# A change to a kernel

A Trainium2 kernel in raw Bass. Each change is traced through the code before it is run; then its result is given, and at the end why.

## The inputs

From the reference program:

~~~python
D_MODEL = 1024
BATCH = 1
SEQ = 256
DEPTH = 2
GRID_W = 64
CTX_LEN = 256
EPS = 1e-6
NEG_INF = -1e30
D_A = 1024
K_A = 3
N_HEADS = 8
N_KV = 2
HEAD_DIM = 128
GROUP = N_HEADS // N_KV
Q_W = N_HEADS * HEAD_DIM
KV_W = N_KV * HEAD_DIM
WINDOW = 128
BLOCK = 128
ROPE_THETA = 10000.0
D_C = 1024
K_C = 4
LRU_BLOCKS = 8
LRU_BS = D_C // LRU_BLOCKS
LRU_C = 8.0
D_D = 1024
K_D = 31
N_BRANCH = 4
D_FF = -(-8 * D_MODEL // (3 * 256)) * 256
SPLIT_SIZES = (D_A, D_A, D_A, Q_W, KV_W, KV_W, D_C, D_C, D_D, D_D, N_BRANCH * D_MODEL)
N_IN = 3 * D_A + Q_W + 2 * KV_W + 2 * D_C + 2 * D_D + N_BRANCH * D_MODEL
kernel_name = 'hybrid_parallel_dit_block'
_drawn_inputs = setup_inputs
def setup_inputs(seed: int = 0) -> dict:
    key = jax.random.key(seed)
    ks = iter(jax.random.split(key, 40))
    f32 = jnp.float32
    def nrm(shape, scale):
        return jax.random.normal(next(ks), shape, f32) * scale
    u = jax.random.uniform(next(ks), (DEPTH, 2, D_C), f32, 0.9, 0.999)
    s = u ** (1.0 / LRU_C)
    lam = jnp.log(s) - jnp.log1p(-s)
    return {
        'x': nrm((BATCH, SEQ, D_MODEL), 1.0),
        'c': nrm((BATCH, D_MODEL), 1.0),
        'ctx': nrm((BATCH, CTX_LEN, D_MODEL), 1.0),
        'c_ctx': nrm((D_MODEL,), 1.0),
        'w_mod': nrm((DEPTH, D_MODEL, 6 * D_MODEL), 0.5 * D_MODEL ** -0.5),
        'b_mod': nrm((DEPTH, 6 * D_MODEL), 0.02),
        'g_mix': 1.0 + nrm((DEPTH, D_MODEL), 0.02),
        'w_in': nrm((DEPTH, D_MODEL, N_IN), D_MODEL ** -0.5),
        'conv_a': nrm((DEPTH, K_A, D_A), K_A ** -0.5),
        'sink': nrm((DEPTH, N_HEADS), 0.5),
        'conv_c': nrm((DEPTH, K_C, D_C), K_C ** -0.5),
        'conv_c_b': nrm((DEPTH, D_C), 0.02),
        'lru_wa': nrm((DEPTH, 2, LRU_BLOCKS, LRU_BS, LRU_BS), LRU_BS ** -0.5),
        'lru_ba': nrm((DEPTH, 2, D_C), 0.02),
        'lru_wx': nrm((DEPTH, 2, LRU_BLOCKS, LRU_BS, LRU_BS), LRU_BS ** -0.5),
        'lru_bx': nrm((DEPTH, 2, D_C), 0.02),
        'lru_lam': lam,
        'conv_d': nrm((DEPTH, K_D, D_D), K_D ** -0.5),
        'conv_d_b': nrm((DEPTH, D_D), 0.02),
        'ln_d_g': 1.0 + nrm((DEPTH, D_D), 0.02),
        'ln_d_b': nrm((DEPTH, D_D), 0.02),
        'w_a_out': nrm((DEPTH, D_A, D_MODEL), D_A ** -0.5),
        'w_b_out': nrm((DEPTH, Q_W, D_MODEL), Q_W ** -0.5),
        'w_c_out': nrm((DEPTH, D_C, D_MODEL), D_C ** -0.5),
        'w_d_out': nrm((DEPTH, D_D, D_MODEL), D_D ** -0.5),
        'w_out': nrm((DEPTH, D_MODEL, D_MODEL), D_MODEL ** -0.5),
        'g_ffn': 1.0 + nrm((DEPTH, D_MODEL), 0.02),
        'w_ffn_in': nrm((DEPTH, D_MODEL, 2 * D_FF), D_MODEL ** -0.5),
        'w_ffn_out': nrm((DEPTH, D_FF, D_MODEL), D_FF ** -0.5),
        'g_final': 1.0 + nrm((D_MODEL,), 0.02),
    }
def setup_inputs(seed=0):
    import zlib
    import numpy as np
    out = dict(_drawn_inputs(seed))
    spreads = {}
    factors = {'g_mix': 3.714,
     'sink': 8.0,
     'lru_ba': 48.656,
     'lru_bx': 37.798,
     'conv_d_b': 38.489,
     'ln_d_g': 64.0,
     'ln_d_b': 64.0,
     'g_ffn': 7.502,
     'g_final': 8.419,
     'conv_c_b': 3.563}
    for name, (base, spread) in spreads.items():
        noise = np.random.default_rng([zlib.crc32(name.encode()), seed]).standard_normal(out[name].shape)
        drawn = base * np.exp(spread * noise) if base else spread * noise
        out[name] = jnp.asarray(drawn.astype(out[name].dtype))
    for name, factor in factors.items():
        out[name] = (out[name] * factor).astype(out[name].dtype)
    return out
~~~

## The kernel

This version passes the check below. Parts that the changes do not touch are left out, as marked.

~~~python
from contextlib import ExitStack
import numpy as np
import concourse.bass as bass
from concourse import mybir
P = 128
F32 = mybir.dt.float32
F32R = mybir.dt.float32r
ALU = mybir.AluOpType
ACT = mybir.ActivationFunctionType
AX = mybir.AxisListType
ds = bass.ds
DEPTH = 2
D = 1024
KC = D // P
NX = 256
NC = 256
NT = NX + NC
HEADS, KVH, HD = 8, 2, 128
# ... lines 19 to 22 left out
FF_PARTS = (8, 8, 6)
PAD = 15
SEG = NX + 2 * PAD
GW = 2 * SEG
UROW = NT + 4
SLAB = KC * 2 * P
HALF = SLAB // 2
SHORT = FF_PARTS[-1] * P
LAST_OUT = f"ff_out{len(FF_PARTS) - 1}"
# ... lines 32 to 40 left out
UNIT_BATCHES = [(0, 2), (2, 6), (6, 8), (8, 20)]
# ... lines 42 to 48 left out
def conv_taps(stage, n):
# ... lines 50 to 55 left out
    raise KeyError(stage)
POOL_WHOLE = ("c_in", "kv", "q", "d_in", "c_out", "b_out", "a_cu", "a_b", "w_out")
# ... lines 58 to 66 left out
    _at += _n
NPRM = _at
STAGES = [("c_in", 8), ("kv", 2), ("q", 4), ("d_in", 8), ("c_out", 8), ("b_out", 8), ("a_cu", 8), ("a_b", 4),
          ("a_out", 8), ("d_out", 8), ("w_out", 4)]
# ... lines 71 to 76 stand in the diff
    return sum(on_gpsimd(x, y, seqs) == gpsimd for x in range(KC) for y in range(seqs) if (x, y) <= (k, c))
def unit_vectors(w):
    return 2 if w < 12 else 1
def unit_sums(w, c):
    return sum(unit_vectors(x) for x in range(w)) + c + 1
def unit_column(w, c):
    at = 0
    for lo, hi in UNIT_BATCHES:
        both = [x for x in range(lo, hi) if unit_vectors(x) == 2]
        if lo <= w < hi:
            return at + 16 * (w - lo if c == 0 else hi - lo + w - lo)
        at += 16 * (hi - lo + len(both))
    raise KeyError(w)
def batch_columns(j):
    lo, hi = UNIT_BATCHES[j]
# ... lines 92 to 109 left out
def build(nc, stream, modw, lruw, xT, cT, prm, rope, consts, outT):
    with ExitStack() as ctx:
        def sb(name, n, dt=F32):
            return ctx.enter_context(nc.sbuf_tensor(name, [P, n], dt))
        def sb_and_rounded(name, n):
            at = (nc.sbuf_base + 31) // 32 * 32
# ... lines 116 to 149 stand in the diff
        IDENT, ONES, ROT = CST[:, 0:P], CST[:, P:2 * P], CST[:, 2 * P:3 * P]
        TRI = [CST[:, 3 * P:4 * P], CST[:, 4 * P:5 * P]]
        COS, SIN = ROPE[:, 0:NX], ROPE[:, NX:2 * NX]
        def tmp(i, a=0, b=NT):
            return TMP[:, i * NT + a:i * NT + b]
        KT = [tmp(0), tmp(1)]
        KH = [SR[:, t * NT:(t + 1) * NT] for t in range(2)]
        KL = [TMPR[:, t * NT:(t + 1) * NT] for t in range(2)]
# ... lines 158 to 160 left out
        PR = [tmp(4).rearrange("p (c t) -> p c t", c=2),
              G[:, 7 * GW:8 * GW].rearrange("p (c t) -> p c t", c=2)[:, :, PAD:PAD + NX]]
        PTH = [TMPR[:, (5 + u) * NT:(6 + u) * NT] for u in range(2)]
        PTL = [PADR[:, u * NT:(u + 1) * NT] for u in range(2)]
# ... lines 165 to 218 left out
        hi_done = [sem(f"hi_done{s}") for s in range(2)]
        lo_done = [[sem(f"lo_done{h}_{s}") for s in range(2)] for h in range(2)]
# ... lines 221 to 312 left out
        def all_out(e, l, stage):
            for s in range(2):
                e.wait_ge(slab_out[s], pair_base(l, stage) + 1)
        def read(e, l, stage):
            for s in range(2):
                e.wait_ge(tile_done[s], 2 * pair_base(l, stage))
        def out_of(e, l, stage, n):
            e.wait_ge(slab_out[n % 2], pair_base(l, stage) + n // 2 + 2)
# ... lines 321 to 329 left out
        def _(sp):
            def load(n, s, words=SLAB):
                sp.dma_start(RAW[:, s * SLAB:s * SLAB + words], slab_of(stream, n)[:, 0:words]).then_inc(raw_loaded[s], 16)
# ... lines 333 to 345 left out
            sp.dma_start(CIN[:, :], cT).then_inc(in_loaded, 16)
# ... lines 347 to 354 left out
            for l in range(DEPTH):
# ... lines 356 to 360 left out
                sp.dma_start(CD[:, :], lruw[l]).then_inc(lru_loaded, 16)
# ... lines 362 to 365 left out
                def weights(i, moved, words=SLAB):
                    for s in range(2):
                        for h in range(2):
                            sp.wait_ge(lo_done[h][s], i + 1)
                        load(2 * i + (2 + s + moved), s, words)
                def loads(first, end):
                    cuts = [pair_base(l, name) + x for name, x in (("d_in", -1), ("c_out", -1), ("b_out", -1), (LAST_OUT, -1), (LAST_OUT, 1))]
                    edges = [first] + [x for x in cuts if first < x < end] + [end]
                    for lo, hi in zip(edges, edges[1:]):
                        moved = 8 if cuts[0] <= lo < cuts[1] else -8 if cuts[1] <= lo < cuts[2] else 0
                        with sp.Fori(lo, hi) as i:
                            weights(i, moved, 2 * SHORT if lo == cuts[3] else SLAB)
# ... lines 378 to 386 left out
                loads(at, (l + 1) * LAYER_SLABS // 2 - (l == DEPTH - 1))
            for j in range(4):
                part = slice(j * KC // 4 * NX, (j + 1) * KC // 4 * NX)
                sp.wait_ge(fin_v, 1 + NX // P + (j + 1) * KC // 4)
                sp.dma_start(outT[:, part], CD[:, part]).then_inc(out_stored, 16)
# ... lines 392 to 401 stand in the diff
                    low(0, s, h)
            runs = [(0, 1, 0)]
            for l in range(DEPTH):
                for name, n in STAGES:
                    first, halves = pair_base(l, name) + 1, 0 if name == "c_in" else 2 if l == 0 or name in POOL_WHOLE else 1
                    if halves == runs[-1][2] and name != "ff_in0":
                        first = runs.pop()[0]
                    runs.append((first, pair_base(l, name) + 1 + n // 2, halves))
            runs[-1] = (runs[-1][0], DEPTH * LAYER_SLABS // 2, runs[-1][2])
            def norm_low(l, nm, c_all):
                for k in range(KC):
                    if nm == "n2" and l == 0 and k == KC - 1:
                        low(pair_base(0, "ff_in0") + 1, 0, 0)
                    for c in range(c_all):
                        if on_gpsimd(k, c, c_all):
                            pool.wait_ge(L[l][nm + "_a"].sem, KC + 1 + k * c_all + c + 1)
                            nh, nl = normed(nm)
                            nc.gpsimd.tensor_tensor(row(nl, k, NX, c * NX), row(S, k, NX, c * NX),
                                                    row(nh, k, NX, c * NX).bitcast(F32), ALU.subtract)\
                                .then_inc(L[l][nm + "_g"].sem, 1)
            ff_first = [pair_base(l, "ff_in0") for l in range(DEPTH)]
            for first, end, halves in [r for r in runs if r[2]]:
                if first - 1 in ff_first:
                    first += 1
                for l in range(DEPTH):
# ... lines 427 to 429 left out
                cuts = [pair_base(l, LAST_OUT) + x for l in range(DEPTH) for x in (0, 2)]
                edges = [first] + [x for x in cuts if first < x < end_of] + [end_of]
                for lo, hi in zip(edges, edges[1:]):
# ... lines 433 to 439 stand in the diff
                        low(end - 1, s, h)
                    norm_low(l, "n2", seqs_of(l))
                    for h in range(1 if l == 0 else 0, 2):
                        low(end, 0, h)
                    for h in range(2 if l == 0 else 1):
                        low(end, 1, h)
        @block.tensor
        def _(pe):
            def mm(out, lhs, rhs, start, stop):
                return nc.tensor.matmul(out, lhs, rhs, start=start, stop=stop)
            def begin(m, s, halves=2, free=1):
                for h in range(halves):
                    pe.wait_ge(lo_done[h][s], m + 1)
# ... lines 453 to 462 stand in the diff
                return mm(out, wl, row(zh, k, w, at), False, k == nk - 1)
# ... lines 464 to 470 stand in the diff
                if norm_lows(k, c_all - 1, c_all, True):
                    pe.wait_ge(L[l][nm + "_g"].sem, norm_lows(k, c_all - 1, c_all, True))
            def slab(m, s, ops, nk=KC, before=None, ready=None, order=(0, 1), halves=2, between=None, free=1):
                begin(m, s, halves, free)
                if ready is not None:
                    for k in range(nk):
                        norm_row_high(k, *ready)
                        if k == KC // 2 and halves == 1:
# ... lines 479 to 512 left out
            def stage(l, name, ops, nk=KC, before=None, pairs=None, ready=None):
                b = pair_base(l, name)
                first, end = pairs or (0, dict(STAGES)[name] // 2)
                def pair(i, start):
                    for s in range(2):
                        slab(i + b, s, ops, nk, before if start == 0 else None, ready if start == 0 and s == 0 else None,
                             halves=1)
# ... lines 520 to 573 left out
            def square_sums(l, nm, w, tiles_):
                for k in tiles_:
                    pe.wait_ge(L[l][nm + "_a"].sem if l < DEPTH else fin_a, k + 1)
# ... lines 577 to 590 left out
            def stage_and_sums(l, name, nk, before, after, nm, w, wo):
# ... lines 592 to 601 left out
                pe.wait_ge(L[after][nm + "_s"].sem if after < DEPTH else fin_s, KC - 3)
                token_sums(row(S, 0, w), w, True, False)
                square_sums(after, nm, w, range(KC - 2, KC)).then_inc(L[after][nm + "_p"].sem if after < DEPTH else fin_p, 1)
# ... lines 605 to 607 left out
                spread(L[after][nm + "_v"].sem if after < DEPTH else fin_v, w)\
                    .then_inc(L[after][nm + "_p"].sem if after < DEPTH else fin_p, 1)
# ... lines 610 to 646 left out
            first_mods(3)
            first_rows(4, range(1))
            first_columns(3)
            first_rows(4, range(1, 2))
# ... lines 651 to 656 stand in the diff
                    pe.wait_ge(a["mod_v"].sem, a["mod_v"].at(0, "m1"))
                b = pair_base(l, "c_in")
                def ru_rg(i, s, ready=None):
                    slab(i + b, s, [(H, NT), (H, W)], ready=ready, halves=1)
                def gates(n):
# ... lines 662 to 664 left out
                    for g in range(4):
                        last = mm(bank(4 + g), CD[:, n * NT + g * P:n * NT + (g + 1) * P], tmp(n % 2), True, True)
# ... lines 667 to 673 left out
                b = pair_base(l, "kv")
                slab(b, 0, [(H, NT), (H, NT)], halves=1)
                gates(KC - 1)
                begin(b, 1)
# ... lines 678 to 684 stand in the diff
                        last = mm(out, HL[:, h0:h0 + P], WH[:, w0:w0 + 2 * P], False, k == KC - 1)
                    if c % 2:
                        last.then_inc(tile_done[1], 1)
                units = 3 if l == 0 else 2
                dv, da, dp = a["di_v"], a["di_a"], a["di_p"]
                def scores(n, u, kv, s):
# ... lines 691 to 694 left out
                    if u < 2:
                        block = slice(u * P, (u + 1) * P)
# ... lines 697 to 769 left out
                stage(l, "c_out", [(H, W), (Z, W)], before=lambda k: pe.wait_ge(a["ci_l"].sem, k + 1), pairs=(0, 3))
# ... lines 771 to 773 left out
                stage(l, "b_out", [(H, W), (Z2 if l else Z, W)], before=lambda k: pe.wait_ge(a["bz_l"].sem, a["bz_l"].at(k, "z")))
# ... lines 775 to 777 left out
                stage(l, "a_out", [(H, W), (Z, W)], before=lambda k: pe.wait_ge(a["ab_v"].sem, a["ab_v"].at(k // 2, f"l{k % 2}")) if l else out_of(pe, l, "a_b", k // 2),
# ... lines 779 to 788 left out
                stage(l, "d_out", [(H, W), (Z, W)], before=lambda k: pe.wait_ge(a["ln_l"].sem, k + 1), pairs=(0, 3))
# ... lines 790 to 795 left out
                for f, nf in enumerate(FF_PARTS):
                    if f == 0:
# ... lines 798 to 800 left out
                        if l == 0:
                            slab(b + 1, 0, [(FH, W), (FH, W)], halves=1, free=0, between=lambda: pe.wait_ge(slab_out[0], b + 2))
                            slab(b + 1, 1, [(FH, W), (FH, W)], halves=1)
                        else:
                            slab(b + 1, 0, [(FH, W), (FH, W)], halves=1, free=0)
                            pe.wait_ge(a["fi0_v"].sem, a["fi0_v"].at(1, "z"))
                            slab(b + 1, 1, [(FH, W), (FH, W)], halves=1, free=0)
                    stage(l, f"ff_in{f}", [(FH, W), (FH, W)], pairs=(2, 4) if f == 0 else None)
                    if l == 0 and f in (0, 2):
                        unit_columns(2 if f == 0 else 3)
                    if f < len(FF_PARTS) - 1:
                        stage(l, f"ff_out{f}", [(FZ, W), (FZ, W)], nf, before=lambda k, f=f: out_of(pe, l, f"ff_in{f}", k))
                    else:
                        stage_and_sums(l, f"ff_out{f}", nf, lambda k, f=f: out_of(pe, l, f"ff_in{f}", k), l + 1, "n1", W, W)
        @block.scalar
# ... lines 816 to 826 stand in the diff
            def table(f):
                if warmed[0]:
                    act.wait_ge(table_set, warmed[0])
                fn(WARM[:, :], EPSC, f).then_inc(table_set, 1)
                warmed[0] += 1
            def mod_copy(q, u):
                act.wait_ge(mod_used[1], u + 1)
                fn(MROW[q % 2], bank(5 + q % 2, NX), ACT.Copy).then_inc(mod_copied, 1)
            def stage(l, name, body, some=None, rows_first=False, opening=None):
                b, pairs = pair_base(l, name), dict(STAGES)[name] // 2
                last = (l, name) == (DEPTH - 1, STAGES[-1][0])
                def one(i, s, more=True, high_first=True, half=HALF):
# ... lines 839 to 849 stand in the diff
                    opening(b)
                    one(0, 1)
                    lo = 1
                with act.Fori(lo, hi) as i:
                    for s in range(2):
                        one(i, s)
                if rows_first:
                    for s in range(2):
                        one(hi, s, high_first=s == 0, half=SHORT if b + pairs == pair_base(l, LAST_OUT) else HALF)
# ... lines 859 to 861 left out
            def norm_squares(l, nm, w, tiles_):
                for k in tiles_:
                    fn(row(S, k, w) if k else bank(7, w), row(X, k, w), ACT.Square)\
                        .then_inc(L[l][nm + "_a"].sem if l < DEPTH else fin_a, 1)
# ... lines 866 to 889 left out
            def unscaled_high(l, rows, shifts=False):
                a, vectors = L[l], range(seqs_of(l))
                if shifts:
                    act.wait_ge(a["mod_v"].sem, a["mod_v"].at(0, "a2" if l else "a3"))
                    for c in vectors:
                        fn(ushift(HH, c), shift_of(c), ACT.Copy).then_inc(a["un_h"].sem, 1)
# ... lines 896 to 937 left out
            fn(SG[:, :], CIN[:, :], ACT.Sigmoid).then_inc(sigmoid_c, 1)
# ... lines 939 to 953 left out
            for l in range(DEPTH):
# ... lines 955 to 967 left out
                def front(n):
                    s, m = n % 2, b + n // 2
                    act.wait_ge(tile_done[s], 2 * m + 1)
                    fn(padded(n, 2), seqs(bank(2 * s), 2), ACT.Copy).then_inc(fa.sem, 1)
# ... lines 972 to 996 left out
                def z_high(n):
                    act.wait_ge(a["ci_r"].sem, a["ci_r"].at(n, "y"))
                    fn(row(ZH, n, W), lru(n, 5, W), ACT.Copy).then_inc(a["ci_h"].sem, 1)
# ... lines 1000 to 1017 left out
                for t in range(2):
                    fn(KR[t], bank(t), ACT.Copy).then_inc(*((slab_out[0], 1) if t else (ks.sem, 1)))
# ... lines 1020 to 1026 left out
                swapped(CD[:, 4 * NT:6 * NT].rearrange("p (t n) -> p t n", t=2), 6).then_inc(ks.sem, 1)
                act.wait_ge(a["ci_l"].sem, KC - 1)
                tiles(b, 1)
                for t in range(2):
                    fn(row(SR, 4 + t), bank(2 + t), ACT.Copy).then_inc(ks.sem, 1)
# ... lines 1032 to 1034 left out
                for t in range(2):
                    fn(KT[t][:, NX:NT], KR[t][:, NX:NT], ACT.Copy).then_inc(ks.sem, 1)
                act.wait_ge(a["kv_v"].sem, a["kv_v"].at(0, "s1"))
                act.wait_ge(ks.sem, ks.at(0, "x1"))
                for t in range(2):
                    fn(KH[t], KT[t], ACT.Copy).then_inc(ks.sem, 1)
# ... lines 1041 to 1044 left out
                def q_in(n, s, m):
# ... lines 1046 to 1053 left out
                    if l == 0:
                        for t in range(2):
                            fn(row(CD, 2 * n + t, NC, NX), bank(2 * s + t, NC, NX), ACT.Copy).then_inc(qs, 1)
# ... lines 1057 to 1060 left out
                def stage_q(n, s):
                    fn(row(SR, 2 + s, W), head_query(l, n), ACT.Copy).then_inc(a["di_qs"].sem, 1)
# ... lines 1063 to 1073 left out
                def probs(n, u):
                    sm = 14 * u
                    act.wait_ge(dv.sem, dv.at(n, f"n{u}"))
                    if u < 2:
                        fn(seqs(bank(4 + u), 2) if l and n == 0 else PR[u], seqs(bank(4 + u), 2), ACT.Exp, scale=SCALE, bias=SM[:, sm + 4:sm + 5],
                           accum_out=SM[:, sm + 6:sm + 7]).then_inc(da.sem, 1)
                    else:
                        for q in range(2):
                            fn(PR[0][:, q], bank(6, NC, q * NC), ACT.Exp, scale=SCALE,
                               bias=SM[:, sm + 4 + q:sm + 5 + q], accum_out=SM[:, sm + 6 + q:sm + 7 + q]).then_inc(da.sem, 1)
                    act.wait_ge(dv.sem, dv.at(n, f"f{u}"))
                    q = 2 if u == 2 else 1
                    fn(SM[:, sm + 8:sm + 8 + q], SM[:, sm + 8:sm + 8 + q], ACT.Exp).then_inc(da.sem, 1)
# ... lines 1087 to 1095 left out
                def head_out(n):
                    act.wait_ge(dp.sem, dp.at(n, "o2" if units == 3 else "o01"))
                    act.wait_ge(a["di_qs"].sem, n + 1)
                    fn(row(CD, n, W), bank(7, W), ACT.Copy).then_inc(a["di_z"].sem, 1)
                def d_in(n, s, m, more=True):
                    def turned(u):
# ... lines 1102 to 1106 left out
                        fn(PTH[u % 2], bank(4 + u), ACT.Copy).then_inc(da.sem, 1)
# ... lines 1108 to 1129 left out
                if l:
                    b = pair_base(l, "c_out")
                    act.wait_ge(a["di_z"].sem, a["di_z"].at(KC - 1, "z"))
                    for n in range(KC):
# ... lines 1134 to 1138 left out
                        fn(row(ZH, n, W, NX), row(CD, n, W), ACT.Copy).then_inc(a["bz_h"].sem, 1)
                else:
# ... lines 1141 to 1147 left out
                    for k in range(KC):
                        fn(row(ZH, k, W), row(CD, k, W), ACT.Copy).then_inc(a["bz_h"].sem, 1)
# ... lines 1150 to 1153 left out
                def a_cu(n, s, m):
                    sa, sv = a["ac_a"], a["ac_v"]
                    fn(tmp(s, 0, W), bank(2 * s, W), ACT.Copy).then_inc(sa.sem, 1)
# ... lines 1157 to 1159 left out
                    fn(row(ZH, n, W), tmp(2 + s, 0, W), ACT.Copy).then_inc(sa.sem, 1)
                stage(l, "a_cu", a_cu)
                def a_b(n, s, m):
                    for t in range(2):
# ... lines 1164 to 1167 left out
                        fn(row(ZH, 2 * n + t, W), bank(6 + t, W) if l else tmp(2 * s + t, 0, W), ACT.Copy).then_inc(a["ab_a"].sem, 1)
# ... lines 1169 to 1171 left out
                for k in range(KC):
                    act.wait_ge(lv.sem, lv.at(0, f"c{k}"))
                    fn(padded(k, C), seqs(row(CD, k, W), C), ACT.Square).then_inc(la.sem, 1)
# ... lines 1175 to 1183 left out
                for k in range(KC):
                    act.wait_ge(lv.sem, max(lv.at(0, f"n{k}"), lv.at(0, f"s{k - 2}") if k > 1 else 0))
                    fn(bank(5 + k % 2, W), row(CD, k, W), ACT.Sigmoid, bias=par(l, "ln_b", k)).then_inc(la.sem, 1)
# ... lines 1187 to 1205 left out
                for k in range(KC):
                    act.wait_ge(lv.sem, lv.at(0, f"s{k}"))
                    fn(row(ZH, k, W), row(CD, k, W), ACT.Copy).then_inc(a["ln_h"].sem, 1)
# ... lines 1209 to 1213 left out
                for s in range(2):
                    if s:
                        act.wait_ge(tile_done[s], 2 * b + 1)
                        for k in range(KC - 1):
                            out_of(act, l, "d_out", k)
                            fn(row(ZH, k, W), row(S, k, W), ACT.Copy).then_inc(a["ws_a"].sem, 1)
# ... lines 1220 to 1227 left out
                fn(row(ZH, KC - 1, W), row(S, KC - 1, W), ACT.Copy).then_inc(a["ws_a"].sem, 1)
# ... lines 1229 to 1241 left out
                fn(tmp(1, 0, W), bank(7, W), ACT.Copy).then_inc(a["un_h"].sem, 1)
                if l:
                    table(ACT.Sigmoid)
                for f in range(len(FF_PARTS)):
                    fa, fv = a[f"fi{f}_a"], a[f"fi{f}_v"]
                    def ff_in(n, s, m):
                        fn(tmp(s, 0, W), bank(2 * s, W), ACT.Sigmoid).then_inc(fa.sem, 1)
                        act.wait_ge(fv.sem, fv.at(n, "z"))
                        fn(row(HH, n, W), bank(7, W), ACT.Copy).then_inc(fa.sem, 1)
                    def unscaled_in(m):
# ... lines 1252 to 1258 left out
                        fn(row(HH, 0, W), bank(7, W), ACT.Copy).then_inc(fa.sem, 1)
# ... lines 1260 to 1270 left out
        def _(dve):
            V = nc.vector
            def tt(out, x, y, op):
                return V.tensor_tensor(out, x, y, op)
# ... lines 1275 to 1278 left out
            MUL, ADD, SUB, MAX = ALU.mult, ALU.add, ALU.subtract, ALU.max
            def stage(l, name, body, some=None, opening=None):
                b, pairs = pair_base(l, name), dict(STAGES)[name] // 2
                last = (l, name) == (DEPTH - 1, STAGES[-1][0])
                def one(i, s, more=True, half=HALF):
# ... lines 1284 to 1290 stand in the diff
                    opening()
                    if l == 0:
                        unit_parts(name, 0)
                    one(0, 1)
                    if l == 0:
                        unit_parts(name, 1)
                    lo = 1
                if l == 0 and any((name, n) in UNIT_PARTS for n in range(2 * lo, 2 * hi)):
                    for i in range(lo, hi):
# ... lines 1300 to 1317 left out
            def unit_part(w, c):
# ... lines 1319 to 1333 left out
                flipped = PADA[:, c * NT:(c + 1) * NT]
# ... lines 1335 to 1342 left out
                    clear_pads(KC)
            def clear_pads(rows_):
                rows = G[:, :].rearrange("p (k n) -> p k n", n=GW)
# ... lines 1346 to 1355 stand in the diff
                la, lv = L[l]["lam_a"], L[l]["lam_v"]
                k0, y, pos, z, z2 = (LT[:, 0:16], LT[:, 16:32], LT[:, 32:48], LT[:, 48:64], LT[:, 64:80])
                dve.wait_ge(la.sem, 2)
# ... lines 1359 to 1363 left out
                tt(z, z, y, MUL).then_inc(lv.sem, 1)
                dve.wait_ge(lv.sem, lv.at(0, "z"))
                tt(z2, z, z, MUL).then_inc(lv.sem, 1)
# ... lines 1367 to 1376 left out
                for j, f in enumerate((-4.0, 2.0)):
                    ts(LC[:, 16 * j:16 * j + 16], k0, f, None, MUL).then_inc(lv.sem, 1)
# ... lines 1379 to 1385 left out
            tt(SILC[:, 30:30 + 32 * KC].rearrange("p (k c) -> p k c", c=32)[:, :, 0:2], CIN[:, :].rearrange("p (k c) -> p k c", c=2),
               SG[:, :].rearrange("p (k c) -> p k c", c=2), MUL).then_inc(silu_c, 1)
# ... lines 1388 to 1393 left out
            for l in range(DEPTH):
# ... lines 1395 to 1398 left out
                def modulation(j, lo, n, vectors=2):
                    dve.wait_ge(mod_cols, MOD_FIRST // 2 + j + 1)
                    for c in range(vectors):
                        tt(MOD[:, c * 48 + lo:c * 48 + lo + n[c]], PS[:, 4, c * n[0]:c * n[0] + n[c]],
                           par(l, "b_mod", lo, n[c]), ADD).then_inc(mv.sem, 1)
                def amplitudes(which, g, off, after, last, vectors=2):
                    dve.wait_ge(mv.sem, mv.at(0, after))
                    for c in range(vectors):
                        stt(AMP[:, (2 * which + c) * KC:(2 * which + c + 1) * KC],
                            MOD[:, c * 48 + off:c * 48 + off + KC], 1.0, par(l, g, 0, KC), ADD, MUL).then_inc(mv.sem, 1)
# ... lines 1409 to 1415 left out
                if l == 0:
# ... lines 1417 to 1420 left out
                    V.memset(rows[:, KC - 1:KC, GW - PAD:GW], 0.0).then_inc(slab_out[1], 1)
# ... lines 1422 to 1425 left out
                    for p in range(KC // 2):
# ... lines 1427 to 1439 left out
                        def first_low(k, c):
                            dve.wait_ge(na, KC + 1 + 2 * k + c + 1)
                            stt(row(HL, k, NX, c * NX), row(S, k, NX, c * NX), MOD[:, c * 48 + k:c * 48 + k + 1],
                                row(HH, k, NX, c * NX).bitcast(F32), ADD, SUB).then_inc(nh, 1)
# ... lines 1444 to 1459 left out
                def norm(nm, which, shift, c_all):
# ... lines 1461 to 1470 left out
                    def lows(k):
                        for c in [c for c in range(c_all) if not on_gpsimd(k, c, c_all)]:
                            dve.wait_ge(na, KC + 1 + k * c_all + c + 1)
                            stt(row(rest, k, NX, c * NX), scratch(nm, k, c, c_all),
                                MOD[:, c * 48 + shift + k:c * 48 + shift + k + 1],
                                row(rounded, k, NX, c * NX).bitcast(F32), ADD, SUB).then_inc(nh, 1)
# ... lines 1477 to 1496 left out
                fa, fv = a["cf_a"], a["cf_v"]
                ar = a["ci_r"]
                def lows(n):
# ... lines 1500 to 1507 stand in the diff
                        dve.wait_ge(a["ci_p"].sem, n - 1)
                        dve.wait_ge(av.sem, av.at(n - 2, "iu1"))
                    dve.wait_ge(fa.sem, fa.at(n, "ru"))
# ... lines 1511 to 1535 left out
                def drives(n):
                    for d in range(2):
                        dve.wait_ge(a["ci_s"].sem, a["ci_s"].at(n, f"s{d}"))
                        dve.wait_ge(av.sem, av.at(n, f"w{d}"))
                        tt(driven(n, d), lru(n, 2 * d + 1), root_home(n, d), MUL).then_inc(ar.sem, 1)
# ... lines 1541 to 1547 left out
                def outputs(n):
                    dve.wait_ge(ar.sem, ar.at(n, "h1"))
                    tt(seqs(lru(n, 0, W), C), ctx_first(lru(n, 4))[:, 0:C], seqs(lru(n, 5, W), C), ADD).then_inc(ar.sem, 1)
# ... lines 1551 to 1577 left out
                def gated(which, first=False, at=0):
                    def body(n, s, m):
                        sa = a[which + "_a"]
                        dve.wait_ge(sa.sem, sa.at(n, "sg"))
                        if first:
                            tt(row(S, n, W), tmp(at + s, 0, W), bank(2 * s + 1, W), MUL).then_inc(slab_out[s], 1)
                        else:
                            sv = a[which + "_v"]
                            dve.wait_ge(slab_out[1 - s], m + (1 + s))
                            tt(bank(7, W), tmp(s, 0, W), bank(2 * s + 1, W), MUL).then_inc(sv.sem, 1)
                            dve.wait_ge(sv.sem, sv.at(n, "t"))
                            tt(row(S, n, W), row(S, n, W), bank(7, W), ADD).then_inc(slab_out[s], 1)
                    return body
                def cosines(sa, sv, n, s, out):
                    for t in range(2):
                        dve.wait_ge(sa.sem, sa.at(n, f"x{t}" if "x0" in sa.names else "sw"))
                        tt(out(t), bank(2 * s + t, NX), COS, MUL).then_inc(*((slab_out[s], 1) if t else (sv.sem, 1)))
                def turned(sv, sa, n, home, out, total=None):
                    dve.wait_ge(sa.sem, sa.at(n, "sw"))
                    for t in range(2):
                        turn = bank(home, NX, t * NX)
                        tt(turn, turn, SIN, MUL).then_inc(sv.sem, 1)
                        dve.wait_ge(sv.sem, sv.at(n, f"b{t}"))
                        tt((total or out)(t), out(t), turn, ADD).then_inc(sv.sem, 1)
# ... lines 1602 to 1605 left out
                for t in range(2):
# ... lines 1607 to 1610 left out
                    tt(KT[t][:, 0:NX], KR[t][:, 0:NX], COS, MUL).then_inc(kv.sem, 1)
                turned(kv, ks, 0, 6, lambda t: KT[t][:, 0:NX])
                for t in range(2):
                    dve.wait_ge(ks.sem, ks.at(0, f"v{t}"))
                    tt(row(SR, 6 + t), bank(2 + t), row(SR, 4 + t).bitcast(F32), SUB).then_inc(*((slab_out[1], 1) if t else (kv.sem, 1)))
                for t in range(2):
                    dve.wait_ge(ks.sem, ks.at(0, f"h{t}"))
                    tt(KL[t], KT[t], KH[t].bitcast(F32), SUB).then_inc(kv.sem, 1)
                def query(n, t):
                    return row(CD, 2 * n + t, NX)
                def q_low(n):
                    s = n % 2
                    dve.wait_ge(a["di_qs"].sem, n + 1)
                    tt(QL[s][:, 0:W], head_query(l, n), QH[s][:, 0:W].bitcast(F32), SUB).then_inc(a["di_ql"].sem, 1)
# ... lines 1625 to 1660 left out
                def normalised(n, u):
# ... lines 1662 to 1672 left out
                    else:
                        for j in range(2):
                            h = PR[0][:, j]
                            ts(h, h, SM[:, 14 * u + 12 + j:14 * u + 13 + j], None, MUL).then_inc(dv.sem, 1)
# ... lines 1677 to 1688 left out
                def turned_low(n, u):
                    dve.wait_ge(da.sem, da.at(n, f"t{u}"))
                    tt(PTL[u % 2], bank(4 + u), PTH[u % 2].bitcast(F32), SUB).then_inc(a["di_l"].sem, 1)
# ... lines 1692 to 1737 left out
                for n in range(KC):
                    s, m = n % 2, b + n // 2
                    conv_d(conv_taps("c_out", n))
                    if n == KC - 1 and l == 0:
                        for k in range(KC):
                            dve.wait_ge(a["bz_h"].sem, a["bz_h"].at(k, "z"))
                            z_low(k, W, row(CD, k, W)).then_inc(a["bz_l"].sem, 1)
                    dve.wait_ge(tile_done[s], 2 * m + 2)
                    gated("co", first=True)(n, s, m)
                    if l:
                        dve.wait_ge(a["bz_h"].sem, a["bz_h"].at(n, "z"))
                        z_low(n, W, row(CD, n, W), NX).then_inc(a["bz_l"].sem, 1)
# ... lines 1750 to 1752 left out
                for n in range(KC):
# ... lines 1754 to 1760 left out
                    tt(part, tmp(s, 0, W), bank(2 * s + 1, W), MUL).then_inc(slab_out[s], 1)
                    conv_d(taps[-1:])
                    dve.wait_ge(slab_out[s], m + 2)
                    tt(row(S, n, W), row(S, n, W), part, ADD).then_inc(a["bo_v"].sem, 1)
                V.memset(PADA[:, :], 0.0).then_inc(a["pad_v"].sem, 1)
# ... lines 1766 to 1794 left out
                for n in range(KC // 2):
# ... lines 1796 to 1806 left out
                    else:
# ... lines 1808 to 1811 left out
                        for t in range(2):
                            dve.wait_ge(sv.sem, sv.at(n, f"e{t}"))
                            tt(tmp(2 * s + t, 0, W), bank(2 * s + t, W), tmp(2 * s + t, 0, W), MUL).then_inc(sv.sem, 1)
# ... lines 1815 to 1835 left out
                for k in range(KC):
                    tt(row(CD, k, W), row(CD, k, W), bank(4, W), SUB).then_inc(lv.sem, 1)
# ... lines 1838 to 1849 left out
                for k in range(KC):
                    stt(row(CD, k, W), row(CD, k, W), par(l, "ln_g", k), bank(4, W), MUL, MUL).then_inc(lv.sem, 1)
# ... lines 1852 to 1868 left out
                for k in range(KC):
                    dve.wait_ge(a["ln_h"].sem, k + 1)
                    z_low(k, W, row(CD, k, W)).then_inc(a["ln_l"].sem, 1)
# ... lines 1872 to 1909 left out
                def added_and_summed(name, gt, after, nm):
                    b, last = pair_base(l, name), (l, name) == (DEPTH - 1, STAGES[-1][0])
                    half = a[residual_of(name) + "_v"].sem
                    sq, part = (L[after][nm + "_a"].sem, L[after][nm + "_s"].sem) if after < DEPTH else (fin_a, fin_s)
                    end = KC - 1 if nm == "n2" else KC - 3
                    def summed(k):
# ... lines 1916 to 1918 left out
                        tt(row(S, 0, W) if k == end else bank(7, W), bank(7, W), row(S, k, W), ADD).then_inc(part, 1)
                    for n in range(KC // 2):
# ... lines 1921 to 1931 left out
                        residual(n, s, gt, 0)[-1].then_inc(half, 1)
# ... lines 1933 to 1944 left out
                def unscaled_low(rows, shifts=False):
                    uh, ul = a["un_h"], a["un_l"]
                    if shifts:
                        for c in range(C):
                            dve.wait_ge(uh.sem, uh.at(0, f"s{c}"))
                            tt(ushift(HL, c), shift_of(c), ushift(HH, c).bitcast(F32), SUB).then_inc(ul.sem, 1)
                    for k in rows:
                        for c in range(C):
                            dve.wait_ge(uh.sem, uh.at(0, f"k{k + (k in (0, 2, 4)) * l}c{c}"))
                            if l:
                                tt(urow(HL, k, c), bank(6, NX, (k % 2) * NX), urow(HH, k, c).bitcast(F32), SUB).then_inc(ul.sem, 1)
                                continue
                            stt(urow(HL, k, c), row(X, k, NX, c * NX), AMP[:, (2 + c) * KC + k:(2 + c) * KC + k + 1],
                                urow(HH, k, c).bitcast(F32), MUL, SUB).then_inc(ul.sem, 1)
# ... lines 1959 to 1961 left out
                for f in range(len(FF_PARTS)):
                    fa, fv = a[f"fi{f}_a"], a[f"fi{f}_v"]
                    def ff_in(n, s, m):
                        dve.wait_ge(fa.sem, fa.at(n, "sg"))
                        tt(tmp(2 + s, 0, W), tmp(s, 0, W), bank(2 * s, W), MUL).then_inc(fv.sem, 1)
# ... lines 1967 to 1971 left out
                    def unscaled_in():
# ... lines 1973 to 1982 left out
                        for c in range(C):
                            half = slice(c * NX, (c + 1) * NX)
# ... lines 1985 to 1988 left out
                        for c in range(C):
                            half = slice(c * NX, (c + 1) * NX)
# ... lines 1991 to 2050 left out
def constants():
    half = HD // 2
# ... lines 2053 to 2101 left out
~~~

## The check

Each version is built for the chip and then run in the instruction-level simulator with its race detector on. The run must end, and the outputs must be finite and agree with the reference within bounds. A version can fail by a data race, a semaphore race, a deadlock, NaN or inf, wrong values, a read of memory that it has not written, or a refusal by the build. The simulator fills memory that was never written with NaN and refuses most reads of bytes that still belong to an earlier tile. The race detector takes semaphore waits and drains, with what follows from them, as order. Queue order serves between TensorE's matmuls and transposes, except in the row-tile case below; on another engine it does not order a compute instruction's write after an earlier compute instruction's read, whatever the distance. It also counts as data races, when nothing orders them, two engines on one PSUM bank and 32-partition quadrant, reads included; two matmuls from different row tiles of one tiling mode into one bank and quadrant; and two Pool instructions in which different Q7 cores both read or both write the same 16 partitions, the cores being counted from each operand's start partition. A wait on an engine's compute instruction covers its earlier compute instructions. Most reads of SBUF or PSUM bytes last written under another tensor's name are refused, padding included.

## Change 1, to the kernel above

~~~diff
--- before.py
+++ after.py
@@ -71,6 +71,9 @@
 for _f, _n in enumerate(FF_PARTS):
     STAGES += [(f"ff_in{_f}", _n), (f"ff_out{_f}", 4)]
 LAYER_SLABS = sum(n for _, n in STAGES)
+WEIGHTS_AT = ((48, 48 + SLAB), (0, SLAB + 64))
+def weights_at(s, m, stage=None):
+    return WEIGHTS_AT[(m if isinstance(m, int) else stage) // (LAYER_SLABS // 2) % DEPTH][s]
 def on_gpsimd(k, c, seqs):
     return seqs == 2 and k >= 2 and c == 1
 def norm_lows(k, c, seqs, gpsimd):
@@ -116,34 +119,34 @@
             return sb(name, n), nc.alloc_sbuf_tensor_at(name + "R", [P, n], F32R, offset=at)
         def sem(name):
             return ctx.enter_context(nc.semaphore(name))
+        MOD = sb("MOD", 2 * 48)
         X = sb("X", KC * NT)
-        HH = sb("HH", KC * UROW, F32R)
-        HL = sb("HL", KC * UROW, F32R)
+        SG = sb("SG", 2 * KC)
+        WH = sb("WH", 2 * SLAB + 64, F32R)
+        WL = sb("WL", 2 * SLAB + 64, F32R)
+        SM = sb("SM", 3 * 14)
         ZH = sb("ZH", KC * NT, F32R)
         ZL = sb("ZL", KC * NT, F32R)
+        HH = sb("HH", KC * UROW, F32R)
+        AMP = sb("AMP", 2 * 2 * KC)
+        HL = sb("HL", KC * UROW, F32R)
         S, SR = sb_and_rounded("S", KC * NT)
+        CD = sb("CD", KC * NT)
+        RAW = sb("RAW", 2 * SLAB)
+        LC = sb("LC", 2 * 16)
+        CIN = sb("CIN", 2 * KC)
+        TMP, TMPR = sb_and_rounded("TMP", 7 * NT)
+        PADA, PADR = sb_and_rounded("PADA", 2 * GW)
         G = sb("G", KC * GW)
-        CD = sb("CD", KC * NT)
-        PADA, PADR = sb_and_rounded("PADA", 2 * GW)
-        RAW = sb("RAW", 2 * SLAB)
-        WH = sb("WH", 2 * SLAB, F32R)
-        WL = sb("WL", 2 * SLAB, F32R)
-        TMP, TMPR = sb_and_rounded("TMP", 7 * NT)
         PRM = sb("PRM", DEPTH * NPRM)
         ROPE = sb("ROPE", 2 * NX)
         CST = sb("CST", 5 * P + 2)
-        MOD = sb("MOD", 2 * 48)
-        AMP = sb("AMP", 2 * 2 * KC)
-        CIN = sb("CIN", 2 * KC)
         SILC = sb("SILC", 32 * KC + 30)
         SELB = sb("SELB", 32)
-        SG = sb("SG", 2 * KC)
-        LC = sb("LC", 2 * 16)
         LT = sb("LT", 5 * 16)
         EPST = sb("EPST", 2)
         WARM = sb("WARM", 1)
         BD2 = sb("BD2", KC)
-        SM = sb("SM", 3 * 14)
         PS = ctx.enter_context(nc.psum_tensor("PS", [P, 8, 512], F32))
         HB = LT[:, 32:64]
         EPSC, EPS4 = EPST[:, 0:1], EPST[:, 1:2]
@@ -392,10 +395,10 @@
             sp.wait_ge(out_stored, 64)
         @block.gpsimd
         def _(pool):
-            def low(m, s, h, half=HALF):
+            def low(m, s, h, half=HALF, stage=None):
                 pool.wait_ge(hi_done[s], 2 * m + (h + 1))
-                a, b = s * SLAB + h * half, s * SLAB + (h + 1) * half
-                nc.gpsimd.tensor_tensor(WL[:, a:b], RAW[:, a:b], WH[:, a:b].bitcast(F32), ALU.subtract)\
+                a, b, w = s * SLAB + h * half, s * SLAB + (h + 1) * half, weights_at(s, m, stage) + h * half
+                nc.gpsimd.tensor_tensor(WL[:, w:w + half], RAW[:, a:b], WH[:, w:w + half].bitcast(F32), ALU.subtract)\
                     .then_inc(lo_done[h][s], 1)
             for s in range(2):
                 for h in range(2):
@@ -433,7 +436,7 @@
                     with pool.Fori(lo, hi) as m:
                         for s in range(2):
                             for h in range(halves):
-                                low(m, s, h, SHORT if lo in cuts[::2] else HALF)
+                                low(m, s, h, SHORT if lo in cuts[::2] else HALF, lo)
                 if end - 1 in ff_first:
                     l = ff_first.index(end - 1)
                     for s, h in ((0, 0), (0, 1), (1, 0), (1, 1)):
@@ -453,10 +456,13 @@
                 pe.wait_ge(slab_out[s], m + free)
             def second_half(m, s):
                 pe.wait_ge(lo_done[1][s], m + 1)
+            layer = [0]
+            def weights_from(s):
+                return weights_at(s, layer[0] * (LAYER_SLABS // 2))
             def products(s, t, z, w, k, nk=KC):
                 zh, zl, at = z
                 out = bank(2 * s + t, w)
-                a = s * SLAB + k * 2 * P + t * P
+                a = weights_from(s) + k * 2 * P + t * P
                 wh, wl = WH[:, a:a + P], WL[:, a:a + P]
                 mm(out, wh, row(zh, k, w, at), k == 0, False)
                 mm(out, wh, row(zl, k, w, at), False, False)
@@ -464,7 +470,7 @@
             def norm_row_high(k, l, nm, c_all):
                 pe.wait_ge(L[l][nm + "_a"].sem, KC + 1 + (k + 1) * c_all)
             def weights_of(s, t, k):
-                a = s * SLAB + k * 2 * P + t * P
+                a = weights_from(s) + k * 2 * P + t * P
                 return WH[:, a:a + P], WL[:, a:a + P]
             def norm_row(k, l, nm, c_all):
                 pe.wait_ge(L[l][nm + "_h"].sem, norm_lows(k, c_all - 1, c_all, False))
@@ -651,6 +657,7 @@
             for k in range(5, KC):
                 first_rows(k)
             for l in range(DEPTH):
+                layer[0] = l
                 a = L[l]
                 W = seqs_of(l) * NX
                 if l > 0:
@@ -678,7 +685,7 @@
                 for c in range(NT // P):
                     out = PS[:, 2 + c // 2, (c % 2) * 2 * P:(c % 2 + 1) * 2 * P]
                     for k in range(KC):
-                        w0 = SLAB + k * 2 * P
+                        w0 = weights_from(1) + k * 2 * P
                         h0 = k * NT + c * P
                         mm(out, HH[:, h0:h0 + P], WH[:, w0:w0 + 2 * P], k == 0, False)
                         mm(out, HH[:, h0:h0 + P], WL[:, w0:w0 + 2 * P], False, False)
@@ -816,11 +823,11 @@
         def _(act):
             def fn(out, in_, f, **kw):
                 return nc.scalar.activation(out, in_, f, **kw)
-            def high(m, s, halves=range(2), half=HALF):
+            def high(m, s, halves=range(2), half=HALF, stage=None):
                 act.wait_ge(raw_loaded[s], 16 * m + 16)
                 for h in halves:
-                    x = slice(s * SLAB + h * half, s * SLAB + (h + 1) * half)
-                    fn(WH[:, x], RAW[:, x], ACT.Copy).then_inc(hi_done[s], 1)
+                    x, w = slice(s * SLAB + h * half, s * SLAB + (h + 1) * half), weights_at(s, m, stage) + h * half
+                    fn(WH[:, w:w + half], RAW[:, x], ACT.Copy).then_inc(hi_done[s], 1)
             def tiles(m, s, t=1):
                 act.wait_ge(tile_done[s], 2 * m + (t + 1))
             warmed = [0]
@@ -839,11 +846,11 @@
                     if more:
                         tiles(i + b, s)
                     if high_first and more:
-                        high(i + (b + 1), s, half=half)
+                        high(i + (b + 1), s, half=half, stage=b)
                     all_out(act, l, name)
                     body(2 * i + s, s, i + b)
                     if not high_first and more:
-                        high(i + (b + 1), s, half=half)
+                        high(i + (b + 1), s, half=half, stage=b)
                 lo, hi = some or (0, pairs - last)
                 hi -= rows_first
                 if opening is not None:
@@ -1284,7 +1291,7 @@
                     dve.wait_ge(tile_done[s], 2 * (i + b) + 2)
                     body(2 * i + s, s, i + b)
                     if l == DEPTH - 1 and more and name not in POOL_WHOLE:
-                        low(i + (b + 1), s, half)
+                        low(i + (b + 1), s, half, b)
                 lo, hi = some or (0, pairs - last)
                 if opening is not None:
                     dve.wait_ge(tile_done[0], 2 * b + 2)
@@ -1346,10 +1353,10 @@
                 V.memset(rows[:, :, 0:PAD], 0.0)
                 V.memset(rows[:, 0:rows_, PAD + NX:PAD + NX + 2 * PAD], 0.0)
                 return V.memset(rows[:, 0:rows_, GW - PAD:GW], 0.0).then_inc(pads_cleared, 1)
-            def low(m, s, half=HALF):
+            def low(m, s, half=HALF, stage=None):
                 dve.wait_ge(hi_done[s], 2 * m + 2)
-                x = slice(s * SLAB + half, s * SLAB + 2 * half)
-                tt(WL[:, x], RAW[:, x], WH[:, x].bitcast(F32), SUB).then_inc(lo_done[1][s], 1)
+                x, w = slice(s * SLAB + half, s * SLAB + 2 * half), weights_at(s, m, stage) + half
+                tt(WL[:, w:w + half], RAW[:, x], WH[:, w:w + half].bitcast(F32), SUB).then_inc(lo_done[1][s], 1)
             def z_low(n, w, src, at=0, zh=ZH, zl=ZL):
                 return tt(row(zl, n, w, at), src, row(zh, n, w, at).bitcast(F32), SUB)
             def decay_rates(l):
@@ -1500,8 +1507,8 @@
                     s, m = n % 2, b + n // 2
                     for h in range(2):
                         dve.wait_ge(hi_done[s], 2 * m + (h + 1))
-                        x = slice(s * SLAB + h * HALF, s * SLAB + (h + 1) * HALF)
-                        tt(WL[:, x], RAW[:, x], WH[:, x].bitcast(F32), SUB).then_inc(lo_done[h][s], 1)
+                        x, w = slice(s * SLAB + h * HALF, s * SLAB + (h + 1) * HALF), weights_at(s, m) + h * HALF
+                        tt(WL[:, w:w + HALF], RAW[:, x], WH[:, w:w + HALF].bitcast(F32), SUB).then_inc(lo_done[h][s], 1)
                 def front(n):
                     s = n % 2
                     if n > 1:
~~~

### Trace

1. The hunks in order.
- Hunk 1: adds `WEIGHTS_AT` and `weights_at`, a per-layer offset for each weight slot.
- Hunk 2: reorders the SBUF allocations; `WH` and `WL` grow from 2 * SLAB to 2 * SLAB + 64 words. No PSUM or semaphore changes.
- Hunk 3: Pool `low` splits the RAW index (`a:b`, unchanged) from the WH/WL index (`w`).
- Hunk 4: Pool's `Fori` passes `lo` as the stage.
- Hunks 5 to 8: PE gets `layer`, `weights_from`, and uses them in `products`, `weights_of` and the V matmuls; `layer[0] = l` opens each layer.
- Hunk 9: ACT `high` gets the same split. Hunk 10: `one` passes `stage=b`.
- Hunks 11 to 13: DVE `low` and the c_in `lows` get the same split.

2. Numbers. SLAB = 8 * 2 * 128 = 2048, HALF = 1024, SHORT = 6 * 128 = 768. Layer slabs: 8+2+4+8+8+8+8+4+8+8+4 = 70, plus 8+4+8+4+6+4 = 34, so 104 slabs or 52 pairs. Pairs 0..51 are layer 0, pairs 52..103 layer 1. Layer 0 slots are [48, 2096) and [2096, 4144); layer 1 slots are [0, 2048) and [2112, 4160). The tensor has 4160 words, so every access is in bounds, exactly so at the top.

3. Do slots of different s overlap across the layer boundary? Layer 1 slot 0 ends at 2048 and layer 0 slot 1 begins at 2096; layer 1 slot 1 begins at 2112 and layer 0 slot 0 ends at 2096. A slot overlaps only its own predecessor, which is what the `tile_done[s]` protocol covers.

4. Half boundaries do shift. Layer 1 slot 0 h1 writes [1024, 2048), touching old h0 [48, 1072) and old h1 [1072, 2096). In slot 1, new h0 [2112, 3136) touches old h1 from 3120. Is a new half written before an old other half is read? `one` runs `tiles(i + b, s)`, which waits `tile_done[s] >= 2 * m + 2`, before `high`; that is both tiles of the old slab, whose matmuls read all of it; ACT's lines that write pair 52 are not printed, and the same order is likely there. TensorE completes matmuls in order per the Trainium skill's TensorE page, so the last tile's increment covers the earlier reads. The old lows are covered too, since PE waited on `lo_done` for both halves. For WL, Pool waits `hi_done[s] >= 2 * m + (h + 1)`, which follows ACT's wait. The order is transitive for both tensors.

5. Which slot does each register-indexed m choose? Inside a `Fori` over several pairs `isinstance(m, int)` is false, so the stage argument decides. The danger is a loop that reaches pair 52 with a layer-0 stage.

Pool: `runs` builds (0,5,0), then (5,36,2), then ff_in0 opens (36,53,2), which contains m = 52. `first - 1` = 35 is in `ff_first`, so first = 37. Cuts are 50, 52, 102, 104, so edges include 37, 50, 52, 53. Segment (50,52) gives stage 50 // 52 = 0; segment (52,53) gives stage 52 // 52 = 1. Pair 52 gets layer 1's slot. `lo in cuts[::2]` compares with 50 and 102, unaffected. Layer 1 runs start at 57 or later and end at 104, so m is at most 103. The definition of `end_of` is not printed.

6. Direct Pool calls: the prologue `low(0, s, h)`, `low(end - 1, s, h)` and `low(end, ...)` use Python ints: 35, 36 and the layer-1 counterparts 87, 88. Each resolves by m. `low(pair_base(0, "ff_in0") + 1, 0, 0)` is 36, an int.

7. ACT: `one(i, s)` in `Fori` uses stage b. For every stage but the last of layer 0, pairs b+1..b+n/2 stay in one layer, so b names the right one. For ff_out2 of layer 0, b = 50 and the trip i = 1 would prefetch pair 52 with stage 50, which would be layer 0's slot while Pool uses layer 1's. With `rows_first`, `hi -= rows_first` peels the last pair and `one(hi, s, ...)` has an int m = 52, so the right slot. Which form serves ff_out2 on ACT lies in lines 1260 to 1270 and 866 to 889, not printed. The printed counterparts on PE (`stage_and_sums`) and DVE (`added_and_summed`, `for n in range(KC // 2)`) unroll this stage in Python, and ACT's `norm_squares` takes Python tile lists. No printed line shows a register reaching 52 there.

8. The layer-1 last stage: its prefetch stops one pair early, so m never exceeds 103; the `% DEPTH` never wraps.

9. DVE `low` runs only under `l == DEPTH - 1`, with b in 52..103 and stage b; correct. The c_in `lows(n)` indexes `n % 2` and waits with Python arithmetic on `b + n // 2`, an int; it serves 1..4 and 53..56, each inside one layer.

10. PE: `layer[0]` starts 0, so the prologue's `first_rows` sees layer 0. It becomes l before layer l's first slab, and Python tracing makes it a constant per emitted instruction. Slabs in layer l have pairs of layer l. For k = 7, t = 1, s = 1, layer 1: 2112 + 1792 + 128 = 4032, end 4160, the top of the slot that ACT wrote. V reads `w0:w0 + 2 * P` from `weights_from(1)`, also matching.

11. SHORT slabs: pair 50 is prefetched by the peeled `one` with half 768 and Pool uses 768; weights end at base + 1536, which nk = 6 rows of 256 words read exactly. No stale or unwritten word is taken in the new offset, since RAW keeps `s * SLAB + h * half`.

12. Words outside the slots: WH words 0..47 and 4144..4159 in layer 0 and 2048..2111 in layer 1 are never read by any printed access. Hidden aliases of WH in left-out lines cannot be checked.

13. Operands: starts 48 and 2112 words are 4-byte aligned; VectorE operands all start at partition 0; Pool touches no PSUM.

14. Space in words: six of 4096 (24576), HH and HL 8256, G 4576, PADA 1144, WH and WL 8320, TMP 3584, ROPE 512, CST 642, small ones 643; 52253 words, 209012 bytes, plus PRM. The SBUF page gives about 208 KiB usable, about 212,800, leaving about 3,800. PRM is 8 * NPRM bytes, and NPRM's lines are left out. Columns suggested by the inputs come to about 456 to 464 per layer, 3648 to 3712 bytes, plus roughly 110 bytes of 32-byte rounding. That just about fits, with roughly 0 to 60 bytes left; the growth is 512 bytes. This is a close margin, not a shown overflow.

15. Reordering and `sb_and_rounded`: S now follows SM (168 bytes), so `(sbuf_base + 31) // 32 * 32` actually rounds, or sees an already rounded base. The formula gives the aligned address at which a 32-byte-padded allocation lands. TMP follows CIN (64 bytes) and PADA follows TMP, both multiples of 32. S and SR coincide provided allocations are 32-byte aligned, which the helper is written for.

16. Weighing: no printed line gives a fault. The riskiest new access is pair 52's switch to layer 1's slot over layer 0's halves, closed for slot 0 by `tiles(i + b, s)` before `high`, for slot 1 likely by a wait that follows the old slab's tiles, and on Pool by the cut at 52. Residual doubt lies in ACT's unseen final stage (wrong values) and the tight space (refusal). The forecast is that the version passes.

Verdict before the run: it passes the check (chance of passing: 80 in 100).

### Result

The version passed the check.

## Why change 1 passed

A near version failed with a data race:

~~~text
RaceCondition: Single-core race (core 0)
WRITE(WH) without proper synchronization with prior op READ(WH) which is PE instruction #5490, but this WRITE is only synchronized with PE instructions through #5488.
Prior Instruction I-5993 :  PE Matmult out=[dt.float32@PS_set+1024:[[4096, 128], [1, 512]]] in=[dt.float32r@HL_set:[[4128, 128], [1, 512]], dt.float32r@WH_set+2048:[[4112, 128], [1, 128]]] start_tensor_calc=False stop_tensor_calc=False tile_size=(128, 128) tile_position=(0, 0) 
[cut]
~~~

From that version to this one:

~~~diff
--- before.py
+++ after.py
@@ -72,7 +72,7 @@
     STAGES += [(f"ff_in{_f}", _n), (f"ff_out{_f}", 4)]
 LAYER_SLABS = sum(n for _, n in STAGES)
-WEIGHTS_AT = (0, 16)
+WEIGHTS_AT = ((48, 48 + SLAB), (0, SLAB + 64))
 def weights_at(s, m, stage=None):
-    return s * SLAB + WEIGHTS_AT[(m if isinstance(m, int) else stage) // (LAYER_SLABS // 2) % DEPTH]
+    return WEIGHTS_AT[(m if isinstance(m, int) else stage) // (LAYER_SLABS // 2) % DEPTH][s]
 def on_gpsimd(k, c, seqs):
     return seqs == 2 and k >= 2 and c == 1
@@ -122,9 +122,8 @@
         MOD = sb("MOD", 2 * 48)
         X = sb("X", KC * NT)
-        WH = sb("WH", 2 * SLAB + max(WEIGHTS_AT), F32R)
+        SG = sb("SG", 2 * KC)
+        WH = sb("WH", 2 * SLAB + 64, F32R)
+        WL = sb("WL", 2 * SLAB + 64, F32R)
         SM = sb("SM", 3 * 14)
-        WL = sb("WL", 2 * SLAB + max(WEIGHTS_AT), F32R)
-        SELB = sb("SELB", 32)
-        SG = sb("SG", 2 * KC)
         ZH = sb("ZH", KC * NT, F32R)
         ZL = sb("ZL", KC * NT, F32R)
@@ -135,13 +134,14 @@
         CD = sb("CD", KC * NT)
         RAW = sb("RAW", 2 * SLAB)
+        LC = sb("LC", 2 * 16)
+        CIN = sb("CIN", 2 * KC)
         TMP, TMPR = sb_and_rounded("TMP", 7 * NT)
+        PADA, PADR = sb_and_rounded("PADA", 2 * GW)
         G = sb("G", KC * GW)
-        PADA, PADR = sb_and_rounded("PADA", 2 * GW)
         PRM = sb("PRM", DEPTH * NPRM)
         ROPE = sb("ROPE", 2 * NX)
         CST = sb("CST", 5 * P + 2)
-        CIN = sb("CIN", 2 * KC)
         SILC = sb("SILC", 32 * KC + 30)
-        LC = sb("LC", 2 * 16)
+        SELB = sb("SELB", 32)
         LT = sb("LT", 5 * 16)
         EPST = sb("EPST", 2)
~~~

The easiest place to break is the layer switch. A new slab is written into slot 0 once slot 0's own tiles are finished, while slot 1 of the old layer may still be in use. `tiles(i + b, s)` waits only on `tile_done[s]`, and for s = 0 that does not cover slot 1's later matmuls, so layer 1's slot 0 must not touch layer 0's slot 1.

With SLAB = 2048, `WEIGHTS_AT = ((48, 48 + SLAB), (0, SLAB + 64))` gives layer 0 [48, 2096) and [2096, 4144), and layer 1 [0, 2048) and [2112, 4160). Each new slot meets only its own predecessor.

The near version's `(0, 16)` put layer 1's slot 0 at [16, 2064) and layer 0's slot 1 at [2048, 4096), sharing 16 words. The message names the read: `WH_set+2048`, `HL_set`, output `PS_set+1024`, which is bank 2. That is slab s = 1, t = 0, k = 0, second matmul (`zl`). The write reached only #5488, likely slot 0's last matmul; #5490 is two later. The writer is cut; likely it is ACT's `high` for pair 52, second half [1040, 2064).

The rule comes from the check: queue positions past the awaited instruction are unordered. WL is laid out alike and would share the same overlap (not run). The chip was not run.

The trace in hindsight. The forecast was right. Step 3 decided it: the slots are disjoint across s, and "A slot overlaps only its own predecessor" is exactly what the near version violates. Step 4 then takes up the shifted halves within one slot. Its old half ranges are those of a full slab, though: the predecessor, pair 51, is short (halves of 768 words), so its halves are [48, 816) and [816, 1584) in slot 0 and [2096, 2864) and [2864, 3632) in slot 1; the same wait covers those in slot 0, and `slab_out[1]`, which DVE raises after its own wait on `tile_done[1]`, those in slot 1.

Step 15 is false where it says "S now follows SM (168 bytes)". S follows HL, whose 8 * 516 * 4 = 16512 bytes are a multiple of 32; ZH follows SM.

Steps 7 and 11 rested on left-out lines about how ACT peels its last pair. Step 14 rested on a guessed NPRM: printed tensors recount to 52253 words, 209012 bytes, leaving about 3,800 of about 212,800. The pass settles that the build finds room and that pair 52's offset agrees between writer and reader in the simulator.

To carry over. When double-buffered weight slots move to new offsets per layer, check every new slot against the other slot's old range, because a wait on `tile_done[0]` does not cover slot 1's later matmuls.
